# A change to a kernel

A Trainium2 kernel in raw Bass for eight cores. Each change is traced through the code before it is run; then its result is given, and at the end why.

## The inputs

From the reference program:

~~~python
D_MODEL = 1024
BATCH = 2
SEQ = 8192
DEPTH = 1
N_GROUPS = 3
HEADS_PER_GROUP = 4
HEAD_DIM = 128
DILATED_CONFIGS = ((128, 1), (512, 4), (2048, 16))
ATTN_WIDTH = N_GROUPS * HEADS_PER_GROUP * HEAD_DIM
ATTN_OUT = HEADS_PER_GROUP * HEAD_DIM
CONV_WIDTH = D_MODEL
CONV_K = 3
D_FF = 2816
EPS = 1e-6
N_MOD = 9
IN_SIZES = (ATTN_WIDTH, ATTN_WIDTH, ATTN_WIDTH, CONV_WIDTH, CONV_WIDTH, CONV_WIDTH, D_MODEL, D_MODEL)
IN_WIDTH = sum(IN_SIZES)
IN_SPLITS = tuple(int(s) for s in np.cumsum(IN_SIZES)[:-1])
kernel_name = "hybrid_dilated_attn_shortconv_macaron_adaln"
def setup_inputs(seed: int = 0) -> dict:
    key = jax.random.key(seed)
    ks = jax.random.split(key, 24)
    f32 = jnp.float32
    L, D = DEPTH, D_MODEL
    def nrm(k, shape, scale):
        return jax.random.normal(k, shape, f32) * scale
    return {
        'x': nrm(ks[0], (BATCH, SEQ, D), 1.0),
        'c': nrm(ks[1], (BATCH, D), 1.0),
        'w_ada': nrm(ks[2], (L, D, N_MOD * D), 0.5 * D ** -0.5),
        'b_ada': nrm(ks[3], (L, N_MOD * D), 0.01),
        'norm_ffn1': 1.0 + nrm(ks[4], (L, D), 0.01),
        'ffn1_w_gate': nrm(ks[5], (L, D, D_FF), D ** -0.5),
        'ffn1_w_up': nrm(ks[6], (L, D, D_FF), D ** -0.5),
        'ffn1_w_down': nrm(ks[7], (L, D_FF, D), D_FF ** -0.5),
        'norm_mix': 1.0 + nrm(ks[8], (L, D), 0.01),
        'w_in': nrm(ks[9], (L, D, IN_WIDTH), D ** -0.5),
        'q_norm': 1.0 + nrm(ks[10], (L, HEAD_DIM), 0.01),
        'k_norm': 1.0 + nrm(ks[11], (L, HEAD_DIM), 0.01),
        'conv_w': nrm(ks[12], (L, CONV_K, CONV_WIDTH), CONV_K ** -0.5),
        'w_attn_branch': nrm(ks[13], (L, ATTN_OUT, D), ATTN_OUT ** -0.5),
        'w_conv_branch': nrm(ks[14], (L, CONV_WIDTH, D), CONV_WIDTH ** -0.5),
        'w_out': nrm(ks[15], (L, D, D), D ** -0.5),
        'norm_ffn2': 1.0 + nrm(ks[16], (L, D), 0.01),
        'ffn2_w_gate': nrm(ks[17], (L, D, D_FF), D ** -0.5),
        'ffn2_w_up': nrm(ks[18], (L, D, D_FF), D ** -0.5),
        'ffn2_w_down': nrm(ks[19], (L, D_FF, D), D_FF ** -0.5),
    }
~~~

## The kernel

This version passes the check below. Parts that the changes do not touch are left out, as marked.

~~~python
from contextlib import ExitStack
import numpy as np
import ml_dtypes
import concourse.bass as bass
import concourse.mybir as mybir
from concourse.bass_utils import run_bass_kernel_spmd
F32 = mybir.dt.float32
BF16 = mybir.dt.bfloat16
AF = mybir.ActivationFunctionType
ALU = mybir.AluOpType
NEG = -30000.0
EPS = 1e-6
D = 1024
KC = 8
DFF = 2816
T = 2048
NT = 16
INW = 9728
class Op:
    __slots__ = ("i", "eng", "fn", "deps", "chan", "chan_val", "needs_inc", "inc_val", "waits", "vc")
    def __init__(self, i, eng, fn, chan):
        self.i = i
        self.eng = eng
        self.fn = fn
        self.chan = chan
# ... lines 26 to 32 left out
    def __init__(self, n):
        self.n = n
        self.w = np.full(n, -1, np.int32)
        self.r = {}
class Prog:
    ENGS = ("pe", "act", "dve", "pool", "sp")
    BLK = {"pe": "tensor", "act": "scalar", "dve": "vector", "pool": "gpsimd", "sp": "sync"}
    OUTS = ("out", "accum_out")
    def __init__(self):
        self.ops = []
        self.mem = {}
        self.spans = {}
        self.chan_last = {}
        self.chan_count = {}
        self.t = 0.0
    def place(self, ap):
        name = ap.tensor.name
        key = (name, ap.offset, tuple(ap.ap), str(ap.dtype))
# ... lines 51 to 69 left out
        return got
    def op(self, eng, name, *args, chan=None, after=(), **kw):
        fn = (name, args, kw)
        op = Op(len(self.ops), eng, fn, chan)
# ... lines 74 to 139 left out
        return op
    def done(self, eng, ops):
        op = Op(len(self.ops), eng, None, None)
        for o in ops:
            if o.chan is None:
                o.needs_inc = True
        op.deps = tuple(sorted(ops, key=lambda o: -o.i))
        self.ops.append(op)
# ... lines 148 to 178 left out
    def emit(self, nc):
        self.settle()
        with ExitStack() as st:
            sems = {("e", e): st.enter_context(nc.semaphore("s_" + e)) for e in self.ENGS}
            for i, c in enumerate(self.chan_count):
                sems[("c", c)] = st.enter_context(nc.semaphore("c_%d" % i))
            block = st.enter_context(nc.Block())
            for e in self.ENGS:
                ops_e = [op for op in self.ops if op.eng == e]
                if not ops_e:
                    continue
                def body(engine, ops_e=ops_e, e=e):
                    for op in ops_e:
                        for k, v in op.waits:
                            engine.wait_ge(sems[k], v)
                        if op.fn is None:
                            continue
                        name, a, kw = op.fn
                        ins = getattr(engine, name)(*a, **kw)
                        if op.chan is not None:
                            ins.then_inc(sems[("c", op.chan)], 16)
                        elif op.needs_inc:
                            ins.then_inc(sems[("e", e)], 1)
                getattr(block, self.BLK[e])(body)
class Task:
    def __init__(self, gen, ready):
        self.gen = gen
        self.ready = ready
        self.done = False
class Lanes:
    def __init__(self, P):
        self.P = P
        self.lanes = {}
    def spawn(self, lane, gen, delay=0.0):
        t = Task(gen, self.P.t + delay)
        self.lanes.setdefault(lane, []).append(t)
        return t
    def step(self, lane):
        q = self.lanes[lane]
        t = q[0]
        try:
            d = next(t.gen)
            t.ready = self.P.t + (d or 0.0)
        except StopIteration:
            t.done = True
            q.pop(0)
    def tick(self):
        for lane in list(self.lanes):
            q = self.lanes[lane]
            if q and q[0].ready <= self.P.t + 1e-6:
                self.step(lane)
    def finish(self, task):
        while not task.done:
            for lane, q in self.lanes.items():
                if task in q:
                    self.step(lane)
                    break
    def drain(self):
        for lane in list(self.lanes):
            while self.lanes[lane]:
                self.step(lane)
def build_nc():
    nc = bass.Bass("TRN2", target_bir_lowering=False)
    def din(name, shape, dt=F32):
        return nc.dram_tensor(name, list(shape), dt, kind="ExternalInput").ap()
    xo_d = din("xo", [128, NT, D])
    xh_d = din("xh", [128, NT, D])
    cT_d = din("cT", [128, KC])
    hm_d = din("hm", [128, 2])
    wada_d = din("w_ada", [D, 9 * D])
    bada_d = din("b_ada", [9 * D])
    gcol_d = din("gcols", [128, 3 * KC])
    qk_d = din("qkn", [128, 2])
    cw_d = din("cw", [128, KC, 3])
    bcol_d = din("bcol", [128, 9 * KC])
    f1 = (din("ffn1_w_gate", [D, DFF]), din("ffn1_w_up", [D, DFF]), din("ffn1_w_down", [DFF, D]))
    f2 = (din("ffn2_w_gate", [D, DFF]), din("ffn2_w_up", [D, DFF]), din("ffn2_w_down", [DFF, D]))
# ... lines 256 to 259 left out
    ident_d = din("ident", [128, 128], BF16)
    masks_d = din("masks", [128, 6, 128], BF16)
    out_d = nc.dram_tensor("out", [128, NT, D], F32, kind="ExternalOutput").ap()
    x1s_d = nc.dram_tensor("x1s", [128, NT, D], F32).ap()
    h2s_d = nc.dram_tensor("h2s", [128, KC, T], BF16).ap()
    P = Prog()
    P.untracked = {"xo", "xh", "cT", "hm", "w_ada", "b_ada", "gcols", "qkn", "cw", "bcol", "ffn1_w_gate",
                   "ffn1_w_up", "ffn1_w_down", "ffn2_w_gate", "ffn2_w_up", "ffn2_w_down", "w_in",
                   "w_attn_branch", "w_conv_branch", "w_out", "ident", "masks", "out"}
    L = Lanes(P)
    st = ExitStack()
    sb = lambda name, shape, dt: st.enter_context(nc.sbuf_tensor(name, list(shape), dt))
    A = sb("A", [128, 32768], BF16)
    B = sb("B", [128, 16384], BF16)
    C = sb("C", [128, 16384], BF16)
    Dw = sb("Dw", [128, 24576], BF16)
    E = sb("E", [128, 8192], BF16)
    ident = sb("ident_s", [128, 128], BF16)
# ... lines 278 to 280 left out
    gtrows = sb("gtrows", [128, 3, D], BF16)
    cols = sb("cols", [128, 64], F32)
    gcols = sb("gcols_s", [128, 3 * KC], F32)
    qk = sb("qk_s", [128, 4], F32)
    cw = sb("cw_s", [128, KC, 3], F32)
    hm = sb("hm_s", [128, 2], F32)
    cact = sb("cact", [128, KC], F32)
    cactb = sb("cactb", [128, KC], BF16)
    bcol = sb("bcol_s", [128, 9 * KC], F32)
    crep = sb("crep", [128, KC, 128], BF16)
    ssb = sb("ssb", [128, 5 * NT], F32)
    rstd = sb("rstd", [128, 5 * NT], F32)
    mhalf = sb("mhalf", [128, 4], F32)
    h2t = sb("h2t", [128, KC, 2], BF16)
    xch = sb("xch", [128, 4], F32)
    pss = [st.enter_context(nc.psum_tensor("ps%d" % i, [128, 512], F32)) for i in range(8)]
    psb = lambda i: pss[i][:].bitcast(BF16)
    xbuf = A[:].bitcast(F32).rearrange("p (n d) -> p n d", n=NT)
    hT = B[:].rearrange("p (k t) -> p k t", k=KC)
    def mm(out, lhsT, rhs, start, stop):
        cols_ = 1
        for _, c in list(rhs.ap)[1:]:
            cols_ *= c
        P.t += max(cols_ / 2400.0, 0.027)
        return P.op("pe", "matmul", out, lhsT=lhsT, rhs=rhs, start=start, stop=stop)
    def turn(out, in_, chan):
        return P.op("sp", "dma_start_transpose", out=out, in_=in_, chan=chan)
    act = lambda **kw: P.op("act", "activation", **kw)
    tt = lambda eng="dve", **kw: P.op(eng, "tensor_tensor", **kw)
    ts = lambda eng="dve", **kw: P.op(eng, "tensor_scalar", **kw)
    stt = lambda **kw: P.op("dve", "scalar_tensor_tensor", **kw)
    cp = lambda **kw: P.op("dve", "tensor_copy", **kw)
    for dst, src in ((cact[:], cT_d), (ident[:], ident_d), (gcols[:], gcol_d), (bcol[:], bcol_d), (hm[:], hm_d),
                     (qk[:, 0:2], qk_d), (cw[:], cw_d), (masks[:], masks_d)):
        P.op("sp", "dma_start", out=dst, in_=src, chan="const")
    def load_x(src_d, tg, after=()):
        P.op("sp", "dma_start", out=xbuf[:, 4 * tg:4 * tg + 4, :], in_=src_d[:, 4 * tg:4 * tg + 4, :],
             chan=("xg", tg), after=after)
    def wide_load(dst, src, chan):
        return P.op("pool", "dma_start", out=dst, in_=src.rearrange("(k p) n -> p k n", p=128), chan=chan)
    for i in range(4):
        P.op("sp", "dma_start", out=xbuf[:, i, :], in_=xh_d[:, i, :], chan=("x0", i))
    slots = [Dw[:, s * 12288:(s + 1) * 12288] for s in range(2)]
    def slot_views(s):
        b = slots[s]
        return (b[:, 0:4096].rearrange("p (k n) -> p k n", k=KC), b[:, 4096:8192].rearrange("p (k n) -> p k n", k=KC),
                b[:, 8192:12288].rearrange("p (j n) -> p j n", j=4))
    SV = [slot_views(s) for s in range(2)]
    def load_gu(w, s, j0, nj):
        wg, wu, _ = SV[s]
        n = nj * 128
        wide_load(wg[:, :, 0:n], w[0][:, j0 * 128:j0 * 128 + n], ("wg", s))
        wide_load(wu[:, :, 0:n], w[1][:, j0 * 128:j0 * 128 + n], ("wu", s))
    def load_d(w, s, j0, nj):
        wide_load(SV[s][2][:, 0:nj, :], w[2][j0 * 128:(j0 + nj) * 128, :], ("wd", s))
    PIECES = [(0, 4), (4, 4), (8, 2), (10, 4), (14, 4), (18, 4)]
    hid = [E[:, i * 2048:(i + 1) * 2048].rearrange("p (j t) -> p j t", j=4) for i in range(2)]
    sgb = [E[:, 4096 + i * 1024:4096 + (i + 1) * 1024].bitcast(F32) for i in range(2)]
    brow = E[0:1, 6144:7168]
    stage = [C[:, 4096 + i * 2048:4096 + (i + 1) * 2048].rearrange("p (k n) -> p k n", k=KC) for i in range(2)]
    class Flat:
        def __init__(self, ap):
            self.full = ap
            self.shape = lambda x: x
            self.parts = [(ap, 0, KC)]
    class Folded:
        def __init__(self, ap):
            self.full = ap
            self.shape = lambda x: x.rearrange("p (a q) -> p a q", a=2)
            self.parts = [(ap[:, 0, :], 0, 4), (ap[:, 1, :], 4, KC)]
    xn_a = [Flat(C[:, 12288 + i * 1024:12288 + (i + 1) * 1024]) for i in range(4)]
    xn_b = [Flat(C[:, i * 1024:(i + 1) * 1024]) for i in range(4)]
    xn_h = lambda tb: [Folded(hT[:, 2 * i:2 * i + 2, tb * 512:(tb + 1) * 512]) for i in range(4)]
    blk = [Dw[:, 12288:20480].rearrange("p (k n) -> p k n", k=KC),
           A[:, 24576:32768].rearrange("p (k n) -> p k n", k=KC),
           A[:, 16384:24576].rearrange("p (k n) -> p k n", k=KC)]
    wide_load(blk[0], wada_d[:, 0:D], "blk0")
    dma1 = wide_load(blk[1], wada_d[:, D:2 * D], "blk1")
    load_gu(f1, 0, *PIECES[0])
    wide_load(blk[2], wada_d[:, 2 * D:3 * D], "blk2")
    P.op("pool", "dma_start", out=brow, in_=bada_d[2 * D:3 * D].rearrange("(o n) -> o n", o=1), chan="brow")
    load_d(f1, 0, *PIECES[0])
    load_x(xh_d, 1, after=[dma1])
    P.op("dve", "memset", ones_bf[:], 1.0)
    P.op("dve", "memset", mhalf[:], -0.5)
    P.op("dve", "memset", ssb[:], 0.0)
    P.op("dve", "memset", cols[:, 56:57], EPS)
    P.op("dve", "memset", cols[:, 57:58], 128 * EPS)
    act(out=cact[:], in_=cact[:], func=AF.Silu)
    cp(out=cactb[:], in_=cact[:])
    for k in range(KC):
        ts(out=crep[:, k, :], in0=ones_bf[:], scalar1=cact[:, k:k + 1], scalar2=None, op0=ALU.mult)
    def mod_chunk(j, c4, w, pb=7):
        role, li = j % 3, j // 3
        if role == 2:
            for k in range(KC):
                mm(pss[pb][:, 0:256], crep[:, k, :], w[:, k, :], k == 0, False)
            mm(pss[pb][:, 0:256], ones_bf[0:1, :], brow[:, c4 * 256:(c4 + 1) * 256], False, True)
            ts(out=gtrows[:, li, c4 * 256:(c4 + 1) * 256], in0=pss[pb][:, 0:256], scalar1=0.5, scalar2=None, op0=ALU.mult)
            return
        c = 2 * c4
        for kc in range(2):
            for k in range(KC):
                mm(pss[pb][:, kc:kc + 1], w[:, k, kc * 128:(kc + 1) * 128], cactb[:, k:k + 1], k == 0, k == KC - 1)
        if role == 0:
            tt(out=cols[:, 16 * li + 8 + c:16 * li + 10 + c], in0=pss[pb][:, 0:2], in1=bcol[:, j * KC + c:j * KC + c + 2], op=ALU.add)
        else:
            tt(out=cols[:, 48 + c:50 + c], in0=pss[pb][:, 0:2], in1=bcol[:, j * KC + c:j * KC + c + 2], op=ALU.add)
            stt(out=cols[:, 16 * li + c:16 * li + c + 2], in0=cols[:, 48 + c:50 + c], scalar=1.0,
                in1=gcols[:, li * KC + c:li * KC + c + 2], op0=ALU.add, op1=ALU.mult)
    def mod_task(j):
        if j % 3 == 2:
            P.op("pool", "dma_start", out=brow, in_=bada_d[j * D:(j + 1) * D].rearrange("(o n) -> o n", o=1), chan="brow")
        for c4 in range(4):
            w = stage[c4 % 2]
            wide_load(w, wada_d[:, j * D + c4 * 256:j * D + (c4 + 1) * 256], ("stage", c4 % 2))
            if c4 % 2 == 1:
                yield 14.0
                mod_chunk(j, c4 - 1, stage[0])
                yield 1.0
                mod_chunk(j, c4, stage[1])
                yield 1.0
    def norm_task(tg, xns, ss, acol, scol, mid=None, post=None, quick=False):
        c0 = ss * NT + 4 * tg
        tk = slice(tg * 512, (tg + 1) * 512)
        for i in range(4):
            act(out=xns[i].full, in_=xns[i].shape(xbuf[:, 4 * tg + i, :]), func=AF.Square, accum_out=ssb[:, c0 + i:c0 + i + 1])
            if not quick:
                yield 1.5
        ts(out=rstd[:, c0:c0 + 4], in0=ssb[:, c0:c0 + 4], scalar1=1.0 / D, scalar2=EPS, op0=ALU.mult, op1=ALU.add)
        tt("pool", out=rstd[:, c0:c0 + 4], in0=rstd[:, c0:c0 + 4], in1=mhalf[:], op=ALU.pow)
        if not quick:
            yield 2.5
        for i in range(4):
            x, r = xns[i].shape(xbuf[:, 4 * tg + i, :]), rstd[:, c0 + i:c0 + i + 1]
            if i % 2 == 0:
                ts("pool", out=xns[i].full, in0=x, scalar1=r, scalar2=0.0, op0=ALU.mult, op1=ALU.add)
            else:
                act(out=xns[i].full, in_=x, func=AF.Identity, scale=r)
            for ap, k0, k1 in xns[i].parts:
                turn(hT[:, k0:k1, tg * 512 + i * 128:tg * 512 + (i + 1) * 128], ap, ("tr", i))
            if not quick and i % 2:
                yield 1.5
        if mid is not None:
            mid()
        if not quick:
            yield 4.5
        for c in range(KC):
            ts(out=hT[:, c, tk], in0=hT[:, c, tk], scalar1=cols[:, acol + c:acol + c + 1],
               scalar2=cols[:, scol + c:scol + c + 1], op0=ALU.mult, op1=ALU.add)
            if not quick and c == 3:
                yield 1.5
        if post is not None:
            post()
    def gu(u, js):
        wg, wu, _ = SV[u.s]
        tk = slice(u.tg * 512, (u.tg + 1) * 512)
        for j in js:
            pg = j % 2
            for k in range(KC):
                mm(pss[pg][:], wg[:, k, j * 128:(j + 1) * 128], hT[:, k, tk], k == 0, k == KC - 1)
            act(out=sgb[pg], in_=pss[pg][:], func=AF.Silu)
            L.tick()
            for k in range(KC):
                mm(pss[2 + pg][:], wu[:, k, j * 128:(j + 1) * 128], hT[:, k, tk], k == 0, k == KC - 1)
            tt(out=hid[u.hb][:, j, :], in0=pss[2 + pg][:], in1=sgb[pg], op=ALU.mult)
            L.tick()
    dctr = [0]
    def down(u, each=None):
        wd = SV[u.s][2]
        for t in range(4):
            n = 4 * u.tg + t
            for hf in range(2):
                pa = 4 + dctr[0] % 3
                dctr[0] += 1
                cs = slice(hf * 512, (hf + 1) * 512)
                for j in range(u.nj):
                    mm(pss[pa][:], hid[u.hb][:, j, t * 128:(t + 1) * 128], wd[:, j, cs], j == 0, j == u.nj - 1)
                tt(out=xbuf[:, n, cs], in0=pss[pa][:], in1=xbuf[:, n, cs], op=ALU.add)
                L.tick()
            if each is not None:
                each(n)
    class Unit:
        pass
    def scale_task(s, nj, gi):
        wd = SV[s][2]
        for j in range(nj):
            tt(out=wd[:, j, :], in0=wd[:, j, :], in1=gtrows[:, gi, :], op=ALU.mult)
            yield 2.5
    def ffn(passes, pre, post, head=None, flip=0, mid0=None, each=None):
        seq = []
        for pi, (w, gi) in enumerate(passes):
            for q, (j0, nj) in enumerate(PIECES):
                seq.append((pi, q, w, gi, j0, nj))
        units, scales = [], {}
        for p, (pi, q, w, gi, j0, nj) in enumerate(seq):
            for tg in range(4):
                u = Unit()
                u.p, u.pi, u.q, u.tg, u.s, u.nj, u.hb, u.gi = p, pi, q, tg, (p + flip) % 2, nj, len(units) % 2, gi
                units.append(u)
        def load(p, what):
            if p >= len(seq):
                return
            pi, q, w, gi, j0, nj = seq[p]
            s = (p + flip) % 2
            if what == 0:
                load_gu(w, s, j0, nj)
            else:
                load_d(w, s, j0, nj)
                scales[p] = L.spawn("scale", scale_task(s, nj, gi), 40.0)
        if head is not None:
            head(load)
        for i, u in enumerate(units):
            if i == 0:
                pre(u)
                gu(u, [0])
            gu(u, range(1, u.nj))
            if u.tg == 3:
                load(u.p + 2, 0)
            if i + 1 < len(units):
                pre(units[i + 1])
                gu(units[i + 1], [0])
            if i == 0 and mid0 is not None:
                mid0()
            if u.tg == 0 and u.p in scales:
                L.finish(scales[u.p])
            down(u, each if u.p == len(seq) - 1 else None)
            if u.tg == 3:
                load(u.p + 2, 1)
            if u.q == len(PIECES) - 1:
                post(u)
    n1 = {}
    for tg in range(4):
        n1[0, tg] = None
    def run(gen):
        for _ in gen:
            pass
    for c4 in range(4):
        mod_chunk(0, c4, blk[0][:, :, c4 * 256:(c4 + 1) * 256], 6)
    for c4 in range(4):
        mod_chunk(1, c4, blk[1][:, :, c4 * 256:(c4 + 1) * 256], 6)
    load_x(xh_d, 3)
    n1[0, 0] = L.spawn("n1", norm_task(0, xn_b, 0, 0, 8, quick=True))
    L.finish(n1[0, 0])
    n1[0, 1] = L.spawn("n1", norm_task(1, xn_b, 0, 0, 8))
    def head(load):
        load(1, 0)
        load(1, 1)
    def mid0():
        for c4 in range(4):
            mod_chunk(2, c4, blk[2][:, :, c4 * 256:(c4 + 1) * 256])
        load_x(xh_d, 2)
        n1[0, 2] = L.spawn("n1", norm_task(2, xn_b, 0, 0, 8), 9.0)
        n1[0, 3] = L.spawn("n1", norm_task(3, xn_b, 0, 0, 8))
        run(scale_task(0, 4, 0))
        for j in (3, 4, 5, 6, 7, 8):
            L.spawn("mod", mod_task(j), 90.0 if j == 3 else 0.0)
    n2 = {}
    def pre(u):
        if u.q == 0:
            if (u.pi, u.tg) not in n1:
                L.finish(n2[0, u.tg])
            L.finish(n1[u.pi, u.tg])
    def post(u):
        tg = u.tg
        tk = slice(tg * 512, (tg + 1) * 512)
        if u.pi == 0:
            def mid():
                load_x(xo_d, tg)
                n1[1, tg] = L.spawn("n1", norm_task(tg, xn_b, 2, 0, 8), 9.0)
            def put():
                P.op("sp", "dma_start", out=h2s_d[:, :, tk], in_=hT[:, :, tk], chan=("h2s", tg))
            n2[0, tg] = L.spawn("n2", norm_task(tg, xn_a, 1, 16, 24, mid, put), 1.5)
        else:
            P.op("sp", "dma_start", out=x1s_d[:, 4 * tg:4 * tg + 4, :], in_=xbuf[:, 4 * tg:4 * tg + 4, :], chan=("x1s", tg))
            n2[1, tg] = L.spawn("n2", norm_task(tg, xn_a, 3, 16, 24), 1.5)
    ring = [[Dw[:, s * 3072 + i * 1024:s * 3072 + (i + 1) * 1024].rearrange("p (k n) -> p k n", k=KC) for i in range(3)]
            for s in range(3)]
    win_v = win_d.rearrange("(k p) n -> p k n", p=128)
    ring_q = []
    GS = (2, 1, 0)
    order = [(g, h) for h in range(4) for g in GS]
# ... lines 563 to 568 left out
    def ring_load():
        i = ring_n[0]
        if i < len(ring_q):
            ring_n[0] += 1
            for j, c0 in enumerate(ring_q[i]):
                P.op("pool", "dma_start", out=ring[i % 3][j], in_=win_v[:, :, c0:c0 + 128], chan=("rg", i % 3, j))
    def post_all(u):
        post(u)
        if u.pi == 1 and u.tg == 0:
            for _ in range(3):
                ring_load()
    ffn([(f1, 0), (f1, 0)], pre, post_all, head, 0, mid0)
    h2h = C[:].rearrange("p (b k t) -> p b k t", b=4, k=KC)
    for tb in range(4):
        if tb == 3:
            L.finish(n2[1, 3])
        P.op("sp", "dma_start", out=h2h[:, tb], in_=h2s_d[:, :, tb * 512:(tb + 1) * 512], chan=("h2h", tb))
    oc = [A[:, 8192 + tb * 6144:8192 + (tb + 1) * 6144] for tb in range(4)]
    oT = [o[:, 0:2048].rearrange("p (h t) -> p h t", h=4) for o in oc]
    cvT = [o[:, 2048:6144].rearrange("p (k t) -> p k t", k=KC) for o in oc]
    num = A[:, 0:4096].bitcast(F32)
    den = A[:, 4096:8192].bitcast(F32)
    Vbs = [oc[1][:, 2048:6144].rearrange("p (b i) -> p b i", b=32), oc[3][:, 2048:6144].rearrange("p (b i) -> p b i", b=32)]
    Kbs = [oc[0][:, 2048:6144], oc[2][:, 2048:6144]]
    VT = Dw[:, 12288:16384]
# ... lines 594 to 596 left out
    rrb = [Dw[:, 9216 + i * 1024:9216 + (i + 1) * 1024].bitcast(F32) for i in range(2)]
    tt(out=qk[:, 2:3], in0=qk[:, 0:1], in1=qk[:, 1:2], op=ALU.mult)
    for g in range(3):
        ts(out=masksh[:, g, :], in0=masks[:, 2 * g, :], scalar1=hm[:, 0:1], scalar2=None, op0=ALU.add)
    def own_dst(flat, g, tb):
        if g == 2:
            return flat[:, tb * 512:(tb + 1) * 512], (lambda ap: ap)
        if g == 1:
            d = flat.rearrange("p (r n a q) -> p r n a q", r=4, n=4, a=4)[:, :, :, tb, :]
            return d, (lambda ap: ap.rearrange("p (r n q) -> p r n q", r=4, n=4))
        d = flat.rearrange("p (b n q) -> p b n q", b=16, n=16)[:, :, 4 * tb:4 * tb + 4, :]
        return d, (lambda ap: ap.rearrange("p (n b q) -> p b n q", n=4, b=16))
    def halo_groups(g):
        if g == 2:
            return [((lambda k, tb=tb: h2h[:, tb, k, :]), 512, (lambda f, tb=tb: f[:, tb * 512:(tb + 1) * 512]),
                     (lambda ap: ap)) for tb in range(4)]
        hq = h2h.rearrange("p b k (n q) -> p b k n q", n=4)
        if g == 1:
            return [((lambda k: hq[:, :, k, :, 96:128]), 512,
                     (lambda f: f[:, 0:512].rearrange("p (r a q) -> p a r q", r=4, a=4)),
                     (lambda ap: ap.rearrange("p (a r q) -> p a r q", a=4, r=4)))]
        return [((lambda k: hq[:, :, k, :, 120:128]), 128, (lambda f: f[:, 0:128]), (lambda ap: ap))]
    NH = {0: 1, 1: 4, 2: 16}
    pctr, qctr, tctr = [0], [0], [0]
    fins = []
    def proj(w, rhs, ncols, kind, dst, shape):
        pb = pctr[0] % 4
        pctr[0] += 1
        for k in range(KC):
            mm(pss[pb][:, 0:ncols], w[:, k, :], rhs(k), k == 0, k == KC - 1)
        if kind == "v":
            cp(out=dst, in_=shape(pss[pb][:, 0:ncols]))
            new = None
        else:
            i2 = qctr[0] % 2
            qctr[0] += 1
            sq, rr = sqb[i2], rrb[i2]
            act(out=sq[:, 0:ncols], in_=pss[pb][:, 0:ncols], func=AF.Square)
            def new():
                mm(pss[4][:, 0:ncols], ones_bf[:], sq[:, 0:ncols], True, True)
                act(out=rr[:, 0:ncols], in_=pss[4][:, 0:ncols], func=AF.Ln, scale=(1.0 if kind == "q" else 1.0 / 128),
                    bias=(cols[:, 57:58] if kind == "q" else cols[:, 56:57]))
                act(out=rr[:, 0:ncols], in_=rr[:, 0:ncols], func=AF.Exp, scale=-0.5)
                if kind == "q":
                    stt(out=dst, in0=pss[pb][:, 0:ncols], scalar=qk[:, 2:3], in1=rr[:, 0:ncols], op0=ALU.mult, op1=ALU.mult)
                else:
                    tt(out=dst, in0=shape(pss[pb][:, 0:ncols]), in1=shape(rr[:, 0:ncols]), op=ALU.mult)
        flush()
        if new is not None:
            fins.append(new)
    def flush():
        while fins:
            fins.pop(0)()
    def v_turn(b0, n, Vb):
        turn(Vb[:, b0:b0 + n, :], VT[:, b0 * 128:(b0 + n) * 128], ("vt", b0))
    def q_block(Q, g, qb):
        if g == 2:
            return Q[:, qb * 128:(qb + 1) * 128]
        if g == 1:
            return Q.rearrange("p (a r q) -> p a r q", a=4, r=4)[:, :, qb // 4, (qb % 4) * 32:(qb % 4) * 32 + 32]
        return Q.rearrange("p (n q) -> p n q", n=16)[:, :, qb * 8:qb * 8 + 8]
    def keys_of(g, qb):
        cur = 16 + qb
        if g == 2:
            return qb, True, cur
        if g == 1:
            return (qb // 4, True, cur) if qb % 4 == 0 else (cur - 1, False, cur)
        return (0, True, cur) if qb == 0 else (cur - 1, False, cur)
    def canon(buf, g, qb4):
        if g == 2:
            return buf[:, qb4 * 512:(qb4 + 1) * 512], (lambda ap: ap)
        if g == 1:
            v = buf.rearrange("p (a r n q) -> p a r n q", a=4, r=4, n=4)[:, :, qb4, :, :]
            return v, (lambda ap: ap.rearrange("p (n a q) -> p a n q", n=4, a=4))
        v = buf.rearrange("p (n c b q) -> p n c b q", n=16, c=4, b=4)[:, :, qb4, :, :]
        return v, (lambda ap: ap.rearrange("p (b n q) -> p n b q", b=4, n=16))
    def attend(g, h, Q, K, Vb):
        first, last = g == GS[0], g == GS[-1]
        def scores(qb4, kbi):
# ... lines 676 to 718 left out
    for i, (g, h) in enumerate(order):
        if i >= 2:
            L.finish(atts[i - 2])
        wv, wq, wk = ring[i % 3]
        Q, K, Vb = Qs[i % 2], Kbs[i % 2], Vbs[i % 2]
        def own(kind, tb, g=g, w={"v": wv, "q": wq, "k": wk}, Q=Q, K=K):
            def f():
                if kind == "q":
                    d, sh = Q[:, tb * 512:(tb + 1) * 512], (lambda ap: ap)
                else:
                    d, sh = own_dst((VT if kind == "v" else K)[:, 2048:4096], g, tb)
                if i == 0:
                    L.finish(n2[1, tb])
                proj(w[kind], lambda k: hT[:, k, tb * 512:(tb + 1) * 512], 512, kind, d, sh)
            return f
        def halo(kind, gr, g=g, w={"v": wv, "k": wk}, K=K):
            rhs, n, dst, sh = gr
            return lambda: proj(w[kind], rhs, n, kind, dst(VT if kind == "v" else K), sh)
        hg = halo_groups(g)
        if i == 0:
            seq = [own(kind, tb) for tb in range(4) for kind in "vqk"] + [lambda: v_turn(16, 16, Vb)]
            seq += [halo("v", x) for x in hg] + [lambda: v_turn(0, NH[g], Vb)] + [halo("k", x) for x in hg]
        else:
            seq = [own("v", tb) for tb in range(4)] + [lambda: v_turn(16, 16, Vb)]
            seq += [halo("v", x) for x in hg] + [lambda: v_turn(0, NH[g], Vb)]
            seq += [own(kind, tb) for tb in range(4) for kind in "qk"] + [halo("k", x) for x in hg]
        for f in seq:
            f()
            L.tick()
        flush()
        ring_load()
        if i == 0:
            hq = h2h.rearrange("p b k (n q) -> p b k n q", n=4)
            cp(out=h2t[:], in_=hq[:, 3, :, 2:4, 127])
        atts.append(L.spawn("att", attend(g, h, Q, K, Vb)))
    wg_all = C[:].rearrange("p (o k n) -> p o k n", o=2, k=KC)
    wide_load(wg_all[:, 0], win_d[:, 7680:8704], "wga")
    wide_load(wg_all[:, 1], win_d[:, 8704:9728], "wgc")
    xc = E[:, 0:4128].bitcast(F32).rearrange("p (n q) -> p n q", n=16)
    ctmp = [E[:, 4128 + i * 1024:4128 + (i + 1) * 1024].bitcast(F32) for i in range(2)]
# ... lines 759 to 762 left out
        for tb in range(4):
# ... lines 764 to 780 left out
    def conv_taps(fc):
        ca = caccs[fc % 2]
        w0, w1, w2 = cw[:, fc, 0:1], cw[:, fc, 1:2], cw[:, fc, 2:3]
        ts(out=ca[:, :, :], in0=xc[:, :, 1:129], scalar1=w2, scalar2=None, op0=ALU.mult)
        for o, a, w in ((ca[:, 1:16, :], xc[:, 0:15, 1:129], w1), (ca[:, 0, :], xc[:, 15, 0:128], w1),
                        (ca[:, 2:16, :], xc[:, 0:14, 1:129], w0), (ca[:, 0:2, :], xc[:, 14:16, 0:128], w0)):
            stt(out=o, in0=a, scalar=w, in1=o, op0=ALU.mult, op1=ALU.add)
    def conv_b(fc, s):
        ca = caccs[fc % 2]
        for tb in range(4):
            pb = 4 + tb
            for k in range(KC):
                mm(pss[pb][:], ring[s][2][:, k, :], hT[:, k, tb * 512:(tb + 1) * 512], k == 0, k == KC - 1)
            tt(out=cvT[tb][:, fc, :], in0=pss[pb][:], in1=ca[:, 4 * tb:4 * tb + 4, :].rearrange("p n q -> p (n q)"), op=ALU.mult)
            L.tick()
    n_att = len(order)
    L.finish(atts[n_att - 2])
    for fc in range(KC):
        conv_uc(fc, (n_att + fc) % 3)
        if fc == 0:
            L.finish(atts[n_att - 1])
            wab = Dw[:, 12288:16384].rearrange("p (h n) -> p h n", h=4)
            wcb = Dw[:, 16384:24576].rearrange("p (k n) -> p k n", k=KC)
            wide_load(wab, wab_d, "wab")
            wide_load(wcb, wcb_d, "wcb")
        conv_taps(fc)
        if fc >= 1:
            conv_b(fc - 1, (n_att + fc - 1) % 3)
            ring_load()
    conv_b(KC - 1, (n_att + KC - 1) % 3)
    wout = E[:].rearrange("p (k n) -> p k n", k=KC)
    wide_load(wout, wout_d, "wout")
    mTs = [Dw[:, i * 4096:(i + 1) * 4096].rearrange("p (k t) -> p k t", k=KC) for i in range(2)]
    tab = [Dw[:, 8192 + i * 1024:8192 + (i + 1) * 1024].bitcast(F32) for i in range(4)]
    def load_x1(tg):
        P.op("sp", "dma_start", out=xbuf[:, 4 * tg:4 * tg + 4, :], in_=x1s_d[:, 4 * tg:4 * tg + 4, :], chan=("xg", tg))
    def scale_out():
        for k in range(KC):
            tt(out=wout[:, k, :], in0=wout[:, k, :], in1=gtrows[:, 1, :], op=ALU.mult)
            yield 2.0
    load_x1(0)
    sc_out = L.spawn("scale", scale_out(), 25.0)
    rot = [0]
    def bank():
        rot[0] += 1
        return pss[rot[0] % 7]
    def wout_group(n, hf):
        p = bank()
        cs = slice(hf * 512, (hf + 1) * 512)
        m = mTs[(n // 4) % 2]
        for k in range(KC):
            mm(p[:], m[:, k, (n % 4) * 128:(n % 4 + 1) * 128], wout[:, k, cs], k == 0, k == KC - 1)
        tt(out=xbuf[:, n, cs], in0=p[:], in1=xbuf[:, n, cs], op=ALU.add)
    n3 = {}
    def spawn_n3(tg):
        xns = xn_h(tg + 1) if tg < 3 else xn_a
        n3[tg] = L.spawn("n3", norm_task(tg, xns, 4, 32, 40), 1.5)
    def wout_task(tg):
        for i in range(8):
            wout_group(4 * tg + i // 2, i % 2)
            yield 3.0
    wo = {}
    mctr = [0]
    for tb in range(4):
        tk = slice(tb * 512, (tb + 1) * 512)
        for o in range(KC):
# ... lines 847 to 849 left out
            ta, tc = tab[2 * i2], tab[2 * i2 + 1]
            for gate, t_, rows, src, wb in ((0, ta, 4, oT[tb], wab), (1, tc, KC, cvT[tb], wcb)):
                p = bank()
                for k in range(KC):
                    mm(p[:], wg_all[:, gate, k, oc_], hT[:, k, tk], k == 0, k == KC - 1)
                act(out=t_, in_=p[:], func=AF.Tanh, scale=0.5)
                L.tick()
                p = bank()
                for k in range(rows):
                    mm(p[:], wb[:, k, oc_], src[:, k, :], k == 0, k == rows - 1)
                stt(out=t_, in0=t_, scalar=1.0, in1=p[:], op0=ALU.add, op1=ALU.mult)
                L.tick()
            tt(out=mTs[tb % 2][:, o, :], in0=ta, in1=tc, op=ALU.add)
        if tb in wo:
            L.finish(wo[tb])
            spawn_n3(tb - 1)
        if tb >= 1:
            load_x1(tb)
        if tb == 0:
            L.finish(sc_out)
        if tb < 2:
            wo[tb + 1] = L.spawn("wo", wout_task(tb), 4.0 if tb == 0 else 12.0)
    def head2(load):
        load(0, 0)
        load(0, 1)
    L.finish(wo[2]) if 2 in wo else None
    def main_out(tg):
        for i in range(8):
            wout_group(4 * tg + i // 2, i % 2)
            L.tick()
        spawn_n3(tg)
    def head3(load):
        load(0, 0)
        load(0, 1)
        main_out(2)
        main_out(3)
        load(1, 0)
        load(1, 1)
    def pre2(u):
        if u.q == 0:
            L.finish(n3[u.tg])
    outs = []
    def each2(n):
        outs.append(P.op("sp", "dma_start", out=out_d[:, n, :], in_=xbuf[:, n, :], chan=("out", n % 4)))
    ffn([(f2, 2)], pre2, lambda u: None, head3, 1, None, each2)
    L.drain()
    P.done("sp", outs[-4:])
    P.emit(nc)
    st.close()
    return nc
def _masks():
    m = np.zeros((128, 6, 128), np.float32)
    pos = np.arange(128)
    where = [16 * (pos % 8) + pos // 8, 4 * (pos % 32) + pos // 32, pos]
    for g in range(3):
        k, q = where[g][:, None], where[g][None, :]
        m[:, 2 * g, :] = np.where(k >= q, 0.0, NEG)
        m[:, 2 * g + 1, :] = np.where(k <= q, 0.0, NEG)
    return m.astype(ml_dtypes.bfloat16)
# ... lines 909 to 931 left out
        hm = np.zeros((128, 2), np.float32)
# ... lines 933 to 938 left out
_NC_CACHE = {}
# ... lines 940 to 950 left out
~~~

## The check

Each version is built for the chip and then run in the instruction-level simulator with its race detector on. The run must end, and the outputs must be finite and agree with the reference within bounds. A version can fail by a data race, a semaphore race, a deadlock, NaN or inf, wrong values, a read of memory that it has not written, or a refusal by the build. The simulator fills memory that was never written with NaN and refuses most reads of bytes that still belong to an earlier tile.

## Change 1, to the kernel above

~~~diff
--- before.py
+++ after.py
@@ -310,16 +310,19 @@
     ts = lambda eng="dve", **kw: P.op(eng, "tensor_scalar", **kw)
     stt = lambda **kw: P.op("dve", "scalar_tensor_tensor", **kw)
     cp = lambda **kw: P.op("dve", "tensor_copy", **kw)
-    for dst, src in ((cact[:], cT_d), (ident[:], ident_d), (gcols[:], gcol_d), (bcol[:], bcol_d), (hm[:], hm_d),
+    def tr(out, in_):
+        P.t += 0.056
+        return P.op("pe", "transpose", out=out, in_=in_, identity=ident[:])
+    P.op("sp", "dma_start", out=cact[:], in_=cT_d, chan="c0")
+    for i in range(4):
+        P.op("sp", "dma_start", out=xbuf[:, i, :], in_=xh_d[:, i, :], chan=("x0", i))
+    for dst, src in ((ident[:], ident_d), (gcols[:], gcol_d), (bcol[:], bcol_d), (hm[:], hm_d),
                      (qk[:, 0:2], qk_d), (cw[:], cw_d), (masks[:], masks_d)):
         P.op("sp", "dma_start", out=dst, in_=src, chan="const")
-    def load_x(src_d, tg, after=()):
-        P.op("sp", "dma_start", out=xbuf[:, 4 * tg:4 * tg + 4, :], in_=src_d[:, 4 * tg:4 * tg + 4, :],
-             chan=("xg", tg), after=after)
+    def load_x(src_d, tg):
+        P.op("pool", "dma_start", out=xbuf[:, 4 * tg:4 * tg + 4, :], in_=src_d[:, 4 * tg:4 * tg + 4, :], chan=("xg", tg))
     def wide_load(dst, src, chan):
         return P.op("pool", "dma_start", out=dst, in_=src.rearrange("(k p) n -> p k n", p=128), chan=chan)
-    for i in range(4):
-        P.op("sp", "dma_start", out=xbuf[:, i, :], in_=xh_d[:, i, :], chan=("x0", i))
     slots = [Dw[:, s * 12288:(s + 1) * 12288] for s in range(2)]
     def slot_views(s):
         b = slots[s]
@@ -334,7 +337,7 @@
     def load_d(w, s, j0, nj):
         wide_load(SV[s][2][:, 0:nj, :], w[2][j0 * 128:(j0 + nj) * 128, :], ("wd", s))
     PIECES = [(0, 4), (4, 4), (8, 2), (10, 4), (14, 4), (18, 4)]
-    hid = [E[:, i * 2048:(i + 1) * 2048].rearrange("p (j t) -> p j t", j=4) for i in range(2)]
+    hid = [b.rearrange("p (j t) -> p j t", j=4) for b in (E[:, 0:2048], E[:, 2048:4096], C[:, 4096:6144], C[:, 6144:8192])]
     sgb = [E[:, 4096 + i * 1024:4096 + (i + 1) * 1024].bitcast(F32) for i in range(2)]
     brow = E[0:1, 6144:7168]
     stage = [C[:, 4096 + i * 2048:4096 + (i + 1) * 2048].rearrange("p (k n) -> p k n", k=KC) for i in range(2)]
@@ -351,16 +354,19 @@
     xn_a = [Flat(C[:, 12288 + i * 1024:12288 + (i + 1) * 1024]) for i in range(4)]
     xn_b = [Flat(C[:, i * 1024:(i + 1) * 1024]) for i in range(4)]
     xn_h = lambda tb: [Folded(hT[:, 2 * i:2 * i + 2, tb * 512:(tb + 1) * 512]) for i in range(4)]
+    hs = C[:, 8192:12288].rearrange("p (k t) -> p k t", k=KC)
     blk = [Dw[:, 12288:20480].rearrange("p (k n) -> p k n", k=KC),
            A[:, 24576:32768].rearrange("p (k n) -> p k n", k=KC),
-           A[:, 16384:24576].rearrange("p (k n) -> p k n", k=KC)]
-    wide_load(blk[0], wada_d[:, 0:D], "blk0")
-    dma1 = wide_load(blk[1], wada_d[:, D:2 * D], "blk1")
-    load_gu(f1, 0, *PIECES[0])
-    wide_load(blk[2], wada_d[:, 2 * D:3 * D], "blk2")
-    P.op("pool", "dma_start", out=brow, in_=bada_d[2 * D:3 * D].rearrange("(o n) -> o n", o=1), chan="brow")
-    load_d(f1, 0, *PIECES[0])
-    load_x(xh_d, 1, after=[dma1])
+           C[:, 8192:16384].rearrange("p (k n) -> p k n", k=KC)]
+    for half in range(2):
+        c = slice(half * 512, (half + 1) * 512)
+        for j in range(2):
+            wide_load(blk[j][:, :, c], wada_d[:, j * D + half * 512:j * D + (half + 1) * 512], ("blk", j, half))
+    for half in range(2):
+        c = slice(half * 256, (half + 1) * 256)
+        for j, nm in ((0, "wg"), (1, "wu")):
+            wide_load(SV[0][j][:, :, c], f1[j][:, c], (nm, "s", half))
+        load_x(xh_d, 1 + half)
     P.op("dve", "memset", ones_bf[:], 1.0)
     P.op("dve", "memset", mhalf[:], -0.5)
     P.op("dve", "memset", ssb[:], 0.0)
@@ -400,38 +406,69 @@
                 yield 1.0
                 mod_chunk(j, c4, stage[1])
                 yield 1.0
-    def norm_task(tg, xns, ss, acol, scol, mid=None, post=None, quick=False):
+    def sumsq(tg, xns, ss, i):
         c0 = ss * NT + 4 * tg
-        tk = slice(tg * 512, (tg + 1) * 512)
-        for i in range(4):
-            act(out=xns[i].full, in_=xns[i].shape(xbuf[:, 4 * tg + i, :]), func=AF.Square, accum_out=ssb[:, c0 + i:c0 + i + 1])
-            if not quick:
-                yield 1.5
+        act(out=xns[i].full, in_=xns[i].shape(xbuf[:, 4 * tg + i, :]), func=AF.Square, accum_out=ssb[:, c0 + i:c0 + i + 1])
+    def roots(tg, ss):
+        c0 = ss * NT + 4 * tg
         ts(out=rstd[:, c0:c0 + 4], in0=ssb[:, c0:c0 + 4], scalar1=1.0 / D, scalar2=EPS, op0=ALU.mult, op1=ALU.add)
         tt("pool", out=rstd[:, c0:c0 + 4], in0=rstd[:, c0:c0 + 4], in1=mhalf[:], op=ALU.pow)
-        if not quick:
-            yield 2.5
+    def scaled(tg, xns, ss, i, other="dve"):
+        c0 = ss * NT + 4 * tg
+        x, r = xns[i].shape(xbuf[:, 4 * tg + i, :]), rstd[:, c0 + i:c0 + i + 1]
+        if i % 2 and other == "act":
+            act(out=xns[i].full, in_=x, func=AF.Identity, scale=r)
+        else:
+            ts("dve" if i % 2 else "pool", out=xns[i].full, in0=x, scalar1=r, scalar2=0.0, op0=ALU.mult, op1=ALU.add)
+    def modulated(out, in_, c, acol, scol, eng):
+        a, b = cols[:, acol + c:acol + c + 1], cols[:, scol + c:scol + c + 1]
+        if eng == "act":
+            act(out=out, in_=in_, func=AF.Identity, scale=a, bias=b)
+        else:
+            ts(eng, out=out, in0=in_, scalar1=a, scalar2=b, op0=ALU.mult, op1=ALU.add)
+    def norm_task(tg, xns, ss, acol, scol, mid=None, post=None, dst=None, hurry=False):
+        if dst is None:
+            dst = hT[:, :, tg * 512:(tg + 1) * 512]
         for i in range(4):
-            x, r = xns[i].shape(xbuf[:, 4 * tg + i, :]), rstd[:, c0 + i:c0 + i + 1]
-            if i % 2 == 0:
-                ts("pool", out=xns[i].full, in0=x, scalar1=r, scalar2=0.0, op0=ALU.mult, op1=ALU.add)
-            else:
-                act(out=xns[i].full, in_=x, func=AF.Identity, scale=r)
+            sumsq(tg, xns, ss, i)
+            if not (hurry and i % 2 == 0):
+                yield 1.5
+        roots(tg, ss)
+        yield 1.0 if hurry else 2.5
+        for i in range(4):
+            scaled(tg, xns, ss, i)
             for ap, k0, k1 in xns[i].parts:
-                turn(hT[:, k0:k1, tg * 512 + i * 128:tg * 512 + (i + 1) * 128], ap, ("tr", i))
-            if not quick and i % 2:
-                yield 1.5
+                turn(dst[:, k0:k1, i * 128:(i + 1) * 128], ap, ("tr", i))
+            if not hurry and i % 2:
+                yield 1.0
         if mid is not None:
             mid()
-        if not quick:
-            yield 4.5
+        yield 8.0
         for c in range(KC):
-            ts(out=hT[:, c, tk], in0=hT[:, c, tk], scalar1=cols[:, acol + c:acol + c + 1],
-               scalar2=cols[:, scol + c:scol + c + 1], op0=ALU.mult, op1=ALU.add)
-            if not quick and c == 3:
-                yield 1.5
+            modulated(dst[:, c, :], dst[:, c, :], c, acol, scol, "pool" if c % 2 and not hurry else "dve")
+            if c == 3 and not hurry:
+                yield 1.0
         if post is not None:
             post()
+    def norm_pe(tg, xns, ss, acol, scol):
+        for i in range(4):
+            sumsq(tg, xns, ss, i)
+            if i % 2:
+                yield 1.5
+        roots(tg, ss)
+        yield 1.5
+        for i in range(4):
+            scaled(tg, xns, ss, i, "act")
+        yield 1.5
+        for f in range(4):
+            for c in (2 * f, 2 * f + 1):
+                for i in range(4):
+                    tr(psb(4 + f)[:, (4 * (c % 2) + i) * 128:(4 * (c % 2) + i + 1) * 128], xns[i].parts[0][0][:, c * 128:(c + 1) * 128])
+            for c in (2 * f, 2 * f + 1):
+                modulated(hT[:, c, tg * 512:(tg + 1) * 512], psb(4 + f)[:, (c % 2) * 512:(c % 2 + 1) * 512], c, acol, scol,
+                          "dve" if c % 2 else "act")
+            if f == 1:
+                yield 1.5
     def gu(u, js):
         wg, wu, _ = SV[u.s]
         tk = slice(u.tg * 512, (u.tg + 1) * 512)
@@ -467,7 +504,7 @@
         for j in range(nj):
             tt(out=wd[:, j, :], in0=wd[:, j, :], in1=gtrows[:, gi, :], op=ALU.mult)
             yield 2.5
-    def ffn(passes, pre, post, head=None, flip=0, mid0=None, each=None):
+    def ffn(passes, pre, post, head=None, flip=0, gates=None, each=None, late=None):
         seq = []
         for pi, (w, gi) in enumerate(passes):
             for q, (j0, nj) in enumerate(PIECES):
@@ -476,7 +513,7 @@
         for p, (pi, q, w, gi, j0, nj) in enumerate(seq):
             for tg in range(4):
                 u = Unit()
-                u.p, u.pi, u.q, u.tg, u.s, u.nj, u.hb, u.gi = p, pi, q, tg, (p + flip) % 2, nj, len(units) % 2, gi
+                u.p, u.pi, u.q, u.tg, u.s, u.nj, u.hb, u.gi = p, pi, q, tg, (p + flip) % 2, nj, len(units) % 2 + (2 if gates is not None and p == 0 and tg >= 2 else 0), gi
                 units.append(u)
         def load(p, what):
             if p >= len(seq):
@@ -490,18 +527,40 @@
                 scales[p] = L.spawn("scale", scale_task(s, nj, gi), 40.0)
         if head is not None:
             head(load)
+        def opening():
+            for u in units[0:4]:
+                pre(u)
+                if u.tg < 3:
+                    gu(u, range(u.nj))
+                else:
+                    gu(u, range(2))
+                    gates()
+                    load(1, 0)
+                    load(1, 1)
+                    gu(u, range(2, u.nj))
+            load(2, 0)
+            for u in units[0:3]:
+                down(u)
+            pre(units[4])
+            gu(units[4], [0])
+            down(units[3])
+            load(2, 1)
         for i, u in enumerate(units):
+            if gates is not None and i < 4:
+                if i == 0:
+                    opening()
+                continue
             if i == 0:
                 pre(u)
                 gu(u, [0])
             gu(u, range(1, u.nj))
+            if i == 1 and late is not None:
+                late(load)
             if u.tg == 3:
                 load(u.p + 2, 0)
             if i + 1 < len(units):
                 pre(units[i + 1])
                 gu(units[i + 1], [0])
-            if i == 0 and mid0 is not None:
-                mid0()
             if u.tg == 0 and u.p in scales:
                 L.finish(scales[u.p])
             down(u, each if u.p == len(seq) - 1 else None)
@@ -510,37 +569,47 @@
             if u.q == len(PIECES) - 1:
                 post(u)
     n1 = {}
-    for tg in range(4):
-        n1[0, tg] = None
     def run(gen):
         for _ in gen:
             pass
-    for c4 in range(4):
-        mod_chunk(0, c4, blk[0][:, :, c4 * 256:(c4 + 1) * 256], 6)
-    for c4 in range(4):
-        mod_chunk(1, c4, blk[1][:, :, c4 * 256:(c4 + 1) * 256], 6)
+    for i in range(4):
+        sumsq(0, xn_b, 0, i)
+    roots(0, 0)
+    for i in range(4):
+        scaled(0, xn_b, 0, i, "act")
+    for i in range(4):
+        for c in range(KC):
+            tr(psb(c // 2)[:, (4 * (c % 2) + i) * 128:(4 * (c % 2) + i + 1) * 128], xn_b[i].parts[0][0][:, c * 128:(c + 1) * 128])
+    for half in range(2):
+        for c4 in (2 * half, 2 * half + 1):
+            for j in range(2):
+                mod_chunk(j, c4, blk[j][:, :, c4 * 256:(c4 + 1) * 256], 6 + j)
+        for c in range(4 * half, 4 * half + 4):
+            modulated(hT[:, c, 0:512], psb(c // 2)[:, (c % 2) * 512:(c % 2 + 1) * 512], c, 0, 8, "dve" if c % 2 else "act")
     load_x(xh_d, 3)
-    n1[0, 0] = L.spawn("n1", norm_task(0, xn_b, 0, 0, 8, quick=True))
-    L.finish(n1[0, 0])
-    n1[0, 1] = L.spawn("n1", norm_task(1, xn_b, 0, 0, 8))
-    def head(load):
-        load(1, 0)
-        load(1, 1)
-    def mid0():
+    wide_load(blk[2], wada_d[:, 2 * D:3 * D], "blk2")
+    P.op("pool", "dma_start", out=brow, in_=bada_d[2 * D:3 * D].rearrange("(o n) -> o n", o=1), chan="brow")
+    load_d(f1, 0, *PIECES[0])
+    n1[0, 0] = None
+    n1[0, 1] = L.spawn("n1", norm_pe(1, xn_b, 0, 0, 8), 6.5)
+    n1[0, 2] = L.spawn("n1", norm_pe(2, xn_b, 0, 0, 8))
+    n1[0, 3] = L.spawn("n1", norm_pe(3, xn_b, 0, 0, 8))
+    def gates():
         for c4 in range(4):
-            mod_chunk(2, c4, blk[2][:, :, c4 * 256:(c4 + 1) * 256])
-        load_x(xh_d, 2)
-        n1[0, 2] = L.spawn("n1", norm_task(2, xn_b, 0, 0, 8), 9.0)
-        n1[0, 3] = L.spawn("n1", norm_task(3, xn_b, 0, 0, 8))
+            mod_chunk(2, c4, blk[2][:, :, c4 * 256:(c4 + 1) * 256], 7 - c4 % 2)
         run(scale_task(0, 4, 0))
         for j in (3, 4, 5, 6, 7, 8):
-            L.spawn("mod", mod_task(j), 90.0 if j == 3 else 0.0)
+            L.spawn("mod", mod_task(j), 70.0 if j == 3 else 0.0)
     n2 = {}
     def pre(u):
         if u.q == 0:
             if (u.pi, u.tg) not in n1:
                 L.finish(n2[0, u.tg])
-            L.finish(n1[u.pi, u.tg])
+            if n1[u.pi, u.tg] is not None:
+                L.finish(n1[u.pi, u.tg])
+            if (u.pi, u.tg) == (1, 3):
+                for tb in range(3):
+                    load_h2h(tb)
     def post(u):
         tg = u.tg
         tk = slice(tg * 512, (tg + 1) * 512)
@@ -549,11 +618,15 @@
                 load_x(xo_d, tg)
                 n1[1, tg] = L.spawn("n1", norm_task(tg, xn_b, 2, 0, 8), 9.0)
             def put():
-                P.op("sp", "dma_start", out=h2s_d[:, :, tk], in_=hT[:, :, tk], chan=("h2s", tg))
-            n2[0, tg] = L.spawn("n2", norm_task(tg, xn_a, 1, 16, 24, mid, put), 1.5)
+                P.op("pool", "dma_start", out=h2s_d[:, :, tk], in_=hs, chan=("h2s", tg))
+            n2[0, tg] = L.spawn("n2", norm_task(tg, xn_a, 1, 16, 24, mid, put, hs), 1.5)
         else:
-            P.op("sp", "dma_start", out=x1s_d[:, 4 * tg:4 * tg + 4, :], in_=xbuf[:, 4 * tg:4 * tg + 4, :], chan=("x1s", tg))
-            n2[1, tg] = L.spawn("n2", norm_task(tg, xn_a, 3, 16, 24), 1.5)
+            def keep():
+                P.op("pool", "dma_start", out=x1s_d[:, 4 * tg:4 * tg + 4, :], in_=xbuf[:, 4 * tg:4 * tg + 4, :], chan=("x1s", tg))
+            n2[1, tg] = L.spawn("n2", norm_task(tg, xn_a, 3, 16, 24, None, keep, None, tg == 3), 0.0 if tg == 3 else 1.5)
+    h2h = C[:].rearrange("p (b k t) -> p b k t", b=4, k=KC)
+    def load_h2h(tb):
+        P.op("pool", "dma_start", out=h2h[:, tb], in_=h2s_d[:, :, tb * 512:(tb + 1) * 512], chan=("h2h", tb))
     ring = [[Dw[:, s * 3072 + i * 1024:s * 3072 + (i + 1) * 1024].rearrange("p (k n) -> p k n", k=KC) for i in range(3)]
             for s in range(3)]
     win_v = win_d.rearrange("(k p) n -> p k n", p=128)
@@ -577,12 +650,7 @@
         if u.pi == 1 and u.tg == 0:
             for _ in range(3):
                 ring_load()
-    ffn([(f1, 0), (f1, 0)], pre, post_all, head, 0, mid0)
-    h2h = C[:].rearrange("p (b k t) -> p b k t", b=4, k=KC)
-    for tb in range(4):
-        if tb == 3:
-            L.finish(n2[1, 3])
-        P.op("sp", "dma_start", out=h2h[:, tb], in_=h2s_d[:, :, tb * 512:(tb + 1) * 512], chan=("h2h", tb))
+    ffn([(f1, 0), (f1, 0)], pre, post_all, None, 0, gates)
     oc = [A[:, 8192 + tb * 6144:8192 + (tb + 1) * 6144] for tb in range(4)]
     oT = [o[:, 0:2048].rearrange("p (h t) -> p h t", h=4) for o in oc]
     cvT = [o[:, 2048:6144].rearrange("p (k t) -> p k t", k=KC) for o in oc]
@@ -736,8 +804,12 @@
             return lambda: proj(w[kind], rhs, n, kind, dst(VT if kind == "v" else K), sh)
         hg = halo_groups(g)
         if i == 0:
-            seq = [own(kind, tb) for tb in range(4) for kind in "vqk"] + [lambda: v_turn(16, 16, Vb)]
-            seq += [halo("v", x) for x in hg] + [lambda: v_turn(0, NH[g], Vb)] + [halo("k", x) for x in hg]
+            def rest():
+                L.finish(n2[1, 3])
+                load_h2h(3)
+            seq = [own(kind, tb) for tb in (0, 1) for kind in "vqk"] + [halo(kind, x) for x in hg[0:3] for kind in "vk"]
+            seq += [own(kind, 2) for kind in "vqk"] + [rest] + [own(kind, 3) for kind in "vqk"]
+            seq += [lambda: v_turn(16, 16, Vb), halo("v", hg[3]), lambda: v_turn(0, NH[g], Vb), halo("k", hg[3])]
         else:
             seq = [own("v", tb) for tb in range(4)] + [lambda: v_turn(16, 16, Vb)]
             seq += [halo("v", x) for x in hg] + [lambda: v_turn(0, NH[g], Vb)]
@@ -813,7 +885,7 @@
     mTs = [Dw[:, i * 4096:(i + 1) * 4096].rearrange("p (k t) -> p k t", k=KC) for i in range(2)]
     tab = [Dw[:, 8192 + i * 1024:8192 + (i + 1) * 1024].bitcast(F32) for i in range(4)]
     def load_x1(tg):
-        P.op("sp", "dma_start", out=xbuf[:, 4 * tg:4 * tg + 4, :], in_=x1s_d[:, 4 * tg:4 * tg + 4, :], chan=("xg", tg))
+        P.op("pool", "dma_start", out=xbuf[:, 4 * tg:4 * tg + 4, :], in_=x1s_d[:, 4 * tg:4 * tg + 4, :], chan=("xg", tg))
     def scale_out():
         for k in range(KC):
             tt(out=wout[:, k, :], in0=wout[:, k, :], in1=gtrows[:, 1, :], op=ALU.mult)
@@ -869,9 +941,6 @@
             L.finish(sc_out)
         if tb < 2:
             wo[tb + 1] = L.spawn("wo", wout_task(tb), 4.0 if tb == 0 else 12.0)
-    def head2(load):
-        load(0, 0)
-        load(0, 1)
     L.finish(wo[2]) if 2 in wo else None
     def main_out(tg):
         for i in range(8):
@@ -883,15 +952,16 @@
         load(0, 1)
         main_out(2)
         main_out(3)
-        load(1, 0)
-        load(1, 1)
     def pre2(u):
         if u.q == 0:
             L.finish(n3[u.tg])
     outs = []
     def each2(n):
         outs.append(P.op("sp", "dma_start", out=out_d[:, n, :], in_=xbuf[:, n, :], chan=("out", n % 4)))
-    ffn([(f2, 2)], pre2, lambda u: None, head3, 1, None, each2)
+    def late2(load):
+        load(1, 0)
+        load(1, 1)
+    ffn([(f2, 2)], pre2, lambda u: None, head3, 1, None, each2, late2)
     L.drain()
     P.done("sp", outs[-4:])
     P.emit(nc)
~~~

### Trace

1. The hunks, in order.
- Setup: new `tr` (PE transpose through `ident`). `cact` gets channel "c0", the xh loads move first, and `load_x` moves to the pool queue.
- `hid` gains C[4096:6144] and C[6144:8192]. `hs` = C[8192:12288]. `blk[2]` moves to C[8192:16384]. Loads are halved, and xh tg 1 and 2 load early.
- `norm_task` is split into helpers and takes `dst`. `norm_pe` uses banks 4 to 7.
- `ffn` gets `opening`, `gates` and `late`. The startup norm for tg 0 uses banks 0 to 3.
- Second norm: results go to `hs`. The x1s store becomes `keep`, after the norm. h2h loads 0 to 2 move into `pre`, load 3 into `rest`.
- The first attention projection is reordered. x1 loads move to pool. `load(1, ·)` of the last ffn moves to `late2`.

2. Startup memory. xbuf token n occupies A[2048n:2048n+2048], so tg 1 is A[8192:16384], tg 2 A[16384:24576] and tg 3 A[24576:32768]. `blk[1]` is tg 3's area, and `load_x(xh_d, 3)` is emitted after all chunks that read it. tg 2 is free because `blk[2]` left A. The gate and up halves cover columns 0:256 and 256:512, which is the width of `PIECES[0]`. `load_d` follows. All bytes have a writer.

3. Startup norm. For c=0, i=0 the transpose writes psb(0)[:, 0:128]; for c=7, i=3 it writes psb(3)[:, 896:1024]. Each bank's 1024 bf16 are all written. Half 0 runs c4 = 0, 1, filling `cols` for c 0 to 3, and then modulates c 0 to 3. Half 1 does 4 to 7. The `blk` halves (columns 0:512, 512:1024) match. Mod chunks use banks 6 and 7, away from the transposes. The Trainium skill's PSUM page says a 2-byte transpose overwrites and never accumulates, with aligned pairs landing properly; 128-wide runs are aligned, and no sum is open in those banks.

4. Operand legality. `modulated` takes "act" or "dve" on PSUM sources; "pool" occurs only in `norm_task`, on hT or `hs`, both SBUF. PSUM reads in bf16 are allowed for both engines. `put` and `keep` keep their dtype.

5. Two readers in one bank: c=0 is read by ACT and c=1 by DVE, both from psb(0), with no data edge between them. The PSUM page says simultaneous reads of one bank by two engines collide on silicon. Does the code order them? `place`, `op` and `settle` are partly left out, so whether PSUM is tracked by bank, readers included, is not visible. The two reads touch disjoint columns and neither writes. This stays an open risk, not a shown fault.

6. `norm_pe` against other PE work. It is stepped only by `L.tick` or `L.finish`, which lie between accumulation groups. Banks 4 to 7 are filled and read inside one generator step: the yield at f == 1 comes after the reads of banks 4 and 5. `gates` (banks 7, 6) and `down` (4 to 6) come after `pre` of unit 3 finished n1[0,3].

7. `opening`. Units 0 to 3 get hb 0, 1, 2, 3. `gates()` writes gtrows[0] and scales slot 0's down weights before the first `down`. `load(1, 0)` overwrites Dw[12288:], where `blk[0]` was fully read. `load(2, 0)` follows the last gu of unit 3, and `load(2, 1)` follows `down(units[3])`. Unit 4 uses hb 0, and `down(units[0])` precedes its gu. At i=4 the loop does gu 1 to 3, finishes scales[1] and goes down. No unit is done twice, since i<4 continues.

8. Do the `stage` loads hit hid 2 and 3 (C[4096:8192]) too soon? The mod task starts 70 after `gates`. Work emitted after it: gu of two j (6.8), three downs (20.5), gu of one j (3.4), one down (6.8), about 37.5. So the last read of hid 3 is emitted first.

9. `hs` is one buffer for four norms. Lane "n2" is serial, and `put` is the task's last act, so norm tg+1 writes `hs` after `put` of tg is emitted. n1[1,tg] may now run before n2[0,tg] ends, but the latter's destination is `hs`, not hT, so they do not mix.

10. The h2h loads in `pre` at (1, 3) overwrite C[0:12288], including `hs`. Can n2[0,3] still be unfinished? `pre` finishes it only if (1,3) is absent from n1. Take time 0 at post(unit 23). A unit costs 20.5, and unit 27's `pre` comes after 20.5 + 20.5 + 10.2 = 51. A norm's yields are 6, 2.5, 2, 8, 1, about 19.5, or roughly 23 with tick rounding. Norms queued from unit 20 lag slightly, so n2[0,3] starts near 9 and ends near 33. `put` is emitted before 51. xn_b is free because n1[1,3] was just finished. The mod tasks take about 6 × 38 and started early in a 450-long pass, so `stage` is free.

11. Delayed `keep`. The first K write is A[12288:12800], in xbuf tg 1. Is tg 1's norm and `keep` emitted? Its spawn is at about −37.5 before the ffn ends; queued behind tg 0 it runs about −33 to −10. So it precedes the write. V lands in A[16384:20480] (tg 2) through `v_turn`, after `own` of tb 2 and 3 finished n2[1,2] and n2[1,3]. num and den come in the attention task, later still.

12. First projection order. g is 2, so `hg` has four groups. Groups 0 to 2 read h2h 0 to 2, loaded in `pre`. `rest` finishes n2[1,3], which frees xn_a = C[12288:16384], then loads block 3, before `halo("v", hg[3])` and the `h2t` copy. `v_turn(16, 16)` follows all own V, and `v_turn(0, 16)` all halo V.

13. New pool-to-pool pairs: pool modulates `hs`, then a pool DMA reads it; pool `scaled` reads xbuf, then pool loads over it. A wait is required. `settle` is left out, but the passing code already had a pool pair, `pow` writing rstd and then pool `ts` reading it, under the same race detector, and the GPSIMD page says such pairs are not ordered across cores in general. The new pairs ask the same machinery.

14. Last ffn. `late2` runs at i == 1, well before unit 4 needs slot 0; mTs and `tab` in Dw[0:12288] are last read in `main_out`, inside the head. scales[1] exists by i == 4. The positional arguments `None, each2, late2` match `gates, each, late`.

15. Deadlock: the printed emitter keeps each queue in list order, and operands depend on ops already listed, so additions only point backwards. Channels: "c0" and ("wg","s",half) are fresh, and ("xg", tg) is issued wholly by pool.

16. Weighing. No certain fault was met. The riskiest new access is `load_h2h(2)` over `hs`, closed by the serial n2 lane and the gap of 33 against 51. The residual doubt is ACT and DVE reading one bank in step 5, which would appear as a bank conflict. The forecast is a pass.

Verdict before the run: it passes the check (chance of passing: 77 in 100).

### Result

The version passed the check. It also gave the right result on a Trainium2 chip.

## Why change 1 passed

A near version read memory that it had not written, or went out of bounds:

~~~text
RuntimeError: Attempt to read data for sbuf tensor gtrows (id: 15) accessed memory that's uninitialized
~~~

From that version to this one:

~~~diff
--- before.py
+++ after.py
@@ -536,4 +536,6 @@
                     gu(u, range(2))
                     gates()
+                    load(1, 0)
+                    load(1, 1)
                     gu(u, range(2, u.nj))
             load(2, 0)
@@ -568,6 +570,4 @@
                 post(u)
     n1 = {}
-    for tg in range(4):
-        n1[0, tg] = None
     def run(gen):
         for _ in gen:
@@ -595,7 +595,4 @@
     n1[0, 2] = L.spawn("n1", norm_pe(2, xn_b, 0, 0, 8))
     n1[0, 3] = L.spawn("n1", norm_pe(3, xn_b, 0, 0, 8))
-    def head(load):
-        load(1, 0)
-        load(1, 1)
     def gates():
         for c4 in range(4):
@@ -654,5 +651,5 @@
             for _ in range(3):
                 ring_load()
-    ffn([(f1, 0), (f1, 0)], pre, post_all, head, 0, gates)
+    ffn([(f1, 0), (f1, 0)], pre, post_all, None, 0, gates)
     oc = [A[:, 8192 + tb * 6144:8192 + (tb + 1) * 6144] for tb in range(4)]
     oT = [o[:, 0:2048].rearrange("p (h t) -> p h t", h=4) for o in oc]
~~~

The easiest place to break was `gtrows`. In `ffn`, `load(1, 1)` spawns `scale_task` with delay 40.0, and that task multiplies the down weights by `gtrows[:, gi, :]`. The only writer of row 0 is `mod_chunk(2, ...)` inside `gates()`. `opening` now calls `gates()` late: after three full `gu` calls (about 13.7 each) and two j of the fourth, 6.8, so about 47.8 of counted time plus the transposes.

The near version called `load(1, 0)` and `load(1, 1)` in `head`, before `opening`. The scale task was therefore ready at 40, and an `L.tick()` emitted its read of `gtrows` before the write was emitted. A dependency list built in emission order cannot make a read wait for a write listed later. The run's message names exactly `gtrows` as uninitialized, and moving these loads out of `head` is the one live difference; the `n1` loop is removed dead code.

Here both loads follow `gates()`, so the scale task cannot exist before row 0 is written. In the older kernel `head` was safe because `mid0` wrote the row after about 17 of counted time, below 40. The rule comes from the code and the message.

The trace in hindsight. The forecast was right. Step 7 came nearest: it places `gates()`, with its scale of slot 0, before the first `down`. It checks `load(1, 0)` only against `blk[0]` and never asks when the task spawned by `load(1, 1)` reads `gtrows`, which is the real risk. Steps 8, 10 and 11 recount correctly (37.5, 51, 37.5).

Step 14 is false in "mTs and `tab` in Dw[0:12288] are last read in `main_out`": `main_out` reads only `mTs`; `tab` is last read by `tt(out=mTs[tb % 2][:, o, :], in0=ta, in1=tc, ...)`, earlier still.

Steps 5 and 13 rested on the left-out `settle` and `place`; the simulator run closes their race doubts for the check, and the separate chip run gave the right result.

To carry over. When a change delays the producer of a scale row in a generator-scheduled kernel, recount the timed delay of every spawned task that reads the row against the new emission point of its write.
